# A change to a kernel

A Trainium2 kernel in raw Bass. Each change is traced through the code before it is run; then its result is given, and at the end why.

## The inputs

From the reference program:

~~~python
D_MODEL = 1024
BATCH = 1
SEQ = 128
DEPTH = 2
DEC_BATCH = 1
DEC_SEQ = 512
PAST_LEN = 128
GRID_W = 64
MIX_W = D_MODEL
HALF_W = MIX_W // 2
CONV_CH = HALF_W
CONV_K = 31
DIFF_HEADS = 4
DIFF_DH = HALF_W // (2 * DIFF_HEADS)
QK_W = DIFF_HEADS * 2 * DIFF_DH
AX_DIM = DIFF_DH // 2
ROPE_BASE = 10000.0
POOL_WINDOWS = (2, 4, 8, 16)
POOL_CH = HALF_W
POOL_GC = POOL_CH // len(POOL_WINDOWS)
SCONV_CH = HALF_W
SCONV_K = 3
N_GROUPS = 4
EXPERTS_PER_GROUP = 8
N_EXPERTS = N_GROUPS * EXPERTS_PER_GROUP
TOP_K = 2
EXPERT_HIDDEN = D_MODEL // 2
MOE_BLOCK = 128
Q_BLOCK = 128
N_EVEN = (DEPTH + 1) // 2
N_ODD = DEPTH // 2
N_ATTN_LAYERS = N_EVEN
EVEN_IN = 2 * CONV_CH + 3 * QK_W
ODD_IN = POOL_CH + 3 * SCONV_CH
EPS = 1e-6
kernel_name = 'hybrid_prefix_diffusion_step'
~~~

The reference program's inputs, by name, type and shape:

~~~text
x_prompt: float32 [1, 128, 1024]
x_sample: float32 [1, 512, 1024]
cache_k: float32 [1, 1, 128, 4, 2, 64]
cache_v: float32 [1, 1, 128, 4, 128]
c: float32 [1, 1024]
c_ctx: float32 [1024]
w_ada: float32 [2, 1024, 6144]
b_ada: float32 [2, 6144]
g_norm1: float32 [2, 1024]
g_norm2: float32 [2, 1024]
g_final: float32 [1024]
w_in_e: float32 [1, 1024, 2560]
conv_a_w: float32 [1, 31, 512]
conv_a_b: float32 [1, 512]
ln_a_g: float32 [1, 512]
ln_a_b: float32 [1, 512]
lam_q1: float32 [1, 64]
lam_k1: float32 [1, 64]
lam_q2: float32 [1, 64]
lam_k2: float32 [1, 64]
subln_g: float32 [1, 128]
w_out_e: float32 [1, 1024, 1024]
w_in_o: float32 [1, 1024, 2048]
pool_w: float32 [1, 4, 128, 128]
pool_scale: float32 [1, 512]
conv_d_w: float32 [1, 3, 512]
w_out_o: float32 [1, 1024, 1024]
w_router_g: float32 [2, 1024, 4]
b_router_g: float32 [2, 4]
w_router_e: float32 [2, 4, 1024, 8]
b_router_e: float32 [2, 4, 8]
w_gate: float32 [2, 32, 1024, 512]
w_up: float32 [2, 32, 1024, 512]
w_down: float32 [2, 32, 512, 1024]
~~~

## The kernel

This version passes the check below. Parts that the changes do not touch are left out, as marked.

~~~python
import math
from contextlib import ExitStack
import numpy as np
import concourse.bass as bass
from concourse import mybir
D, TOK, NT, DC = 1024, 640, 5, 8
NS, NP = 512, 128
HALF, HC = 512, 4
HEADS, DH, PAST = 4, 64, 128
TAPS, GRID_W, AX = 31, 64, 32
NG, EPG = 4, 8
NE = NG * EPG
CAP = 64
OVER = (2 * TOK) // (CAP + 1) + 1
PAIRS = NE // 2
NBLK = NE + OVER
MORE = -(-TOK // CAP) - 1
NOROW = 65536.0
EPS = 1e-6
LAM_INIT = 0.8 - 0.6 * math.exp(-0.3 * 0)
SLOT = 4096
WINDOWS = (2, 4, 8, 16)
def shape_constants():
# ... lines 24 to 36 left out
    square = np.concatenate([np.eye(128, dtype=np.float32), np.ones((128, 128), np.float32), strict, rot,
                             np.cos(ang), np.sin(ang), np.tile(np.array([1, 0, 0, 1], np.float32), (128, 1))], axis=1)
# ... lines 39 to 43 left out
    iotas = np.concatenate([np.arange(NG) - 100, np.arange(EPG) - 100, np.arange(NE), np.tile(np.arange(CAP), 2),
                            np.arange(NBLK), np.arange(OVER), CAP * np.arange(1, MORE + 1)]).astype(np.float32)
    rows = np.zeros((128, 2, 2, NT), np.float32)
# ... lines 47 to 53 left out
def build(nc, a, out):
    f32, i32 = mybir.dt.float32, mybir.dt.int32
    ALU, ACT, AX_X = mybir.AluOpType, mybir.ActivationFunctionType, mybir.AxisListType.X
    SP, PE, DVE, POOL, ACTE = (mybir.EngineType.SP, mybir.EngineType.PE, mybir.EngineType.DVE,
                               mybir.EngineType.Pool, mybir.EngineType.Activation)
    ctx = ExitStack()
    with ctx:
        def sb(name, cols, dt=f32):
            return ctx.enter_context(nc.sbuf_tensor(name, [128, cols], dt))
        X = sb("x_residual", NT * D)[:, :].rearrange("p (t d) -> p t d", t=NT)
        BC = sb("gates_by_token", 4 * D)[:, :].rearrange("p (q c d) -> p q c d", q=2, c=2)
        RING = sb("weight_ring", 6 * SLOT)
        SQ = sb("square_consts", 4 * 128 + 2 * NS + 4)
        ident, ones, strict, rot = (SQ[:, i * 128:(i + 1) * 128] for i in range(4))
        cos, sin = SQ[:, 512:512 + NS], SQ[:, 512 + NS:512 + 2 * NS]
        SEL = [SQ[:, 512 + 2 * NS + 2 * c:514 + 2 * NS + 2 * c] for c in range(2)]
        NIO = NG + EPG + NE + 2 * CAP + NBLK + OVER + MORE
        IO = sb("iotas", NIO)
# ... lines 72 to 76 left out
        ROWN = sb("row_numbers", 21)
        ROWS = ROWN[:, 0:20].rearrange("p (s k t) -> p s k t", s=2, k=2)
        HALFROW = ROWN[:, 20:21]
# ... lines 80 to 83 left out
        conv_bT, ln_gT, ln_bT, pool_sT = (P1[:, 16 + 4 * i:20 + 4 * i] for i in range(4))
        conv_wT = P2[:, 0:124].rearrange("p (t j) -> p t j", t=TAPS)
        sublnT = P2[:, 124:125]
        sconv_wT = P3[:, 0:12].rearrange("p (t j) -> p t j", t=3)
        condT = sb("cond_T", 16)
        MOD = sb("modulation_T", 2 * 32)[:, :].rearrange("p (l s c) -> p l c s", l=2, s=2)
        SC1 = sb("scale1_T", 32)[:, :].rearrange("p (l k s) -> p l k s", l=2, k=8)
        EDG = sb("pool_edges", HC * 16)[:, :].rearrange("p (j e w) -> p j e w", j=HC, e=2)
        BF = mybir.dt.bfloat16
        strict_bf, ones_bf = sb("strict_bf", 128, BF), sb("ones_bf", 128, BF)
        CHB = sb("chosen_bf", NT * NE, BF)
        WR = sb("router_weights", 2 * DC * 36)[:, :].rearrange("p (l k n) -> p l k n", l=2, k=DC)
        BR = sb("router_bias", 72)[:, :].rearrange("p (l n) -> p l n", l=2)
        small = sb("small", 160)
        ssq, rstd = small[:, 0:5], small[:, 5:10]
        lam2, laml, lam_neg = small[:, 10:12], small[:, 12:14], small[:, 14:15]
        eps1 = small[:, 15:16]
        oss, orstd = small[:, 20:40], small[:, 40:60]
        smx, snb, sl, sr = (small[:, 60 + 4 * i:64 + 4 * i].rearrange("p (u c) -> p u c", u=2) for i in range(4))
        sub2 = small[:, 80:81]
        WT1, WT2 = small[:, 90:95], small[:, 95:100]
        IDX = sb("row_index_table", 2 * NBLK, i32)
        NBK = sb("further_blocks", 1 + OVER, i32)
        GI = [sb(f"gather_rows_{i}", 1, i32) for i in range(2)]
        SI = [sb(f"scatter_rows_{i}", 1, i32) for i in range(2)]
        SCR_N = 15872
        SCR = sb("scratch", SCR_N)
        def scr(at, n):
            assert at + n <= SCR_N
            return SCR[:, at:at + n]
        def slot(s):
            return RING[:, s * SLOT:(s + 1) * SLOT]
        free45 = RING[:, 4 * SLOT:6 * SLOT]
        hT = scr(0, DC * TOK).rearrange("p (k t) -> p k t", k=DC)
        XN = free45[:, 0:NT * D].rearrange("p (t d) -> p t d", t=NT)
        GW = BC.rearrange("p q c d -> p (q c d)")
        ACC = GW[:, 2048:4096].rearrange("p (u c n) -> p u c n", u=2, c=2)
        UPW, UOW = 15 * 3 + TOK, 15 + TOK
        LATE = HC * UPW
        INI = [[GW[:, 512 * i:512 * i + 512] for i in range(2)], [free45[:, LATE + 512 * i:LATE + 512 * i + 512] for i in range(2)]]
        MROW, GROW = GW[0:2, 1024:1536], GW[0:2, 1536:2048]
        MALL, PE_BIAS = GW[:, 1024:1536], [GW[:, 1536:2048], scr(5120, 512)]
        qT = scr(5120, HC * TOK).rearrange("p (h t) -> p h t", h=HC)
        kT = scr(7680, HC * TOK).rearrange("p (h t) -> p h t", h=HC)
        V = scr(10240, NT * HALF).rearrange("p (t n) -> p t n", t=NT)
        KC = scr(12800, HALF)
        kcT = scr(13312, HALF).rearrange("p (h t) -> p h t", h=HC)
        VC = scr(13824, HALF)
        GA = scr(14336, TOK)
        SG = scr(14976, TOK)
        AT = scr(14336, 2 * TOK).rearrange("p (u t) -> p u t", u=2)
        LAMV = scr(15616, 4 * DH)
        UP = free45[:, 0:HC * UPW].rearrange("p (j w) -> p j w", j=HC)
        UO = free45[:, HC * UPW:HC * (UPW + UOW)].rearrange("p (j w) -> p j w", j=HC)
        assert HC * (UPW + UOW) + HC * TOK <= 2 * SLOT
        catU = free45[:, HC * (UPW + UOW):HC * (UPW + UOW) + HC * TOK].rearrange("p (j t) -> p j t", j=HC)
        QC, RQ = catU[:, 0, 0:NS], catU[:, 1, 0:NS]
        QZ = free45[:, 0:HC * TOK].rearrange("p (h t) -> p h t", h=HC)
        MU, RS = scr(14336, UOW), scr(14336 + UOW, UOW)
        SQB = [scr(i * UOW, UOW) for i in range(2)]
        PR = scr(0, 4 * TOK).rearrange("p (u c t) -> p u c t", u=2, c=2)
        OR = scr(2560, NT * HALF).rearrange("p (t n) -> p t n", t=NT)
        oT = scr(5120, HC * TOK).rearrange("p (h t) -> p h t", h=HC)
        XPW = 8 * 3 + TOK
        TPW = 3 + TOK
        XP = scr(5120, XPW)
        PS2 = [scr(5800 + 700 * i, XPW) for i in range(2)]
        DP = scr(7200, 2 * TOK).rearrange("p (u t) -> p u t", u=2)
        HD = scr(8480, TOK)
        CG = scr(9120, TOK)
        TP = scr(9760, HC * 650).rearrange("p (j w) -> p j w", j=HC)
        CA = scr(12360, TPW)
        BG = scr(13010, TOK)
        PW = scr(13650, HC * 128).rearrange("p (j e) -> p j e", j=HC)
        CAT = free45[:, 0:DC * TOK].rearrange("p (k t) -> p k t", k=DC)
# ... lines 159 to 161 left out
        TMP = scr(14848, 512)
        XG = [scr(7680 + 512 * i, 512) for i in range(2)]
        XGT = [scr(512 * i, 512) for i in range(2)]
        SIL = [scr(1024 + 256 * i, 256) for i in range(2)]
        HID = [scr(1536 + 256 * i, 256) for i in range(2)]
        HIDT = [scr(2048 + 256 * i, 256) for i in range(2)]
        YR = [scr(2560 + 512 * i, 512) for i in range(2)]
        POSH_AT = 3584
        POSH = scr(POSH_AT, 20 * CAP).rearrange("p (a c) -> p a c", a=10)
        VAL = scr(POSH_AT + 20 * CAP, 20 * NBLK).rearrange("p (s a b) -> p s a b", s=2, a=10)
        EQB = scr(POSH_AT + 20 * CAP + 20 * NBLK, 10 * NBLK).rearrange("p (a b) -> p a b", a=10)
        assert POSH_AT + 20 * CAP + 30 * NBLK <= 7680
        RT = 12800
        YB = [scr(2 * D * i, 2 * D) for i in range(NT)]
        GF = scr(10240, D)
        PB = [ctx.enter_context(nc.psum_tensor(f"psum_pair_{n}", [128, 1024], f32)) for n in "ABCD"]
        A_, B_, C_, D_ = range(4)
        def bank(pair, par, n=512):
            return PB[pair][:, 512 * par:512 * par + n]
        h2_dram = nc.dram_tensor("h2_rows", [2 * TOK, D // 2], f32, kind="Internal").ap()
        mod_dram = nc.dram_tensor("modulation_rows", [2, 2, 6 * D], f32, kind="Internal").ap()
        y_dram = nc.dram_tensor("expert_rows", [4 * TOK, D // 2], f32, kind="Internal").ap()
        h2_whole = h2_dram.rearrange("(r two) d -> r (two d)", two=2)
        sems = {}
        def sig(name, *at):
            key = "_".join([name, *map(str, at)])
            if key not in sems:
                sems[key] = ctx.enter_context(nc.semaphore(key))
            return sems[key]
# ... lines 191 to 193 left out
        def ada(l, c):
            return ("ada", l, c), a["w_ada"][l].rearrange("(k p) n -> p k n", p=128)[:, :, c * 512:(c + 1) * 512]
        def mix(tag, c):
            w = {"in_e": a["w_in_e"], "out_e": a["w_out_e"], "in_o": a["w_in_o"], "out_o": a["w_out_o"]}[tag][0]
            return (tag, c), w.rearrange("(k p) n -> p k n", p=128)[:, :, c * 512:(c + 1) * 512]
# ... lines 199 to 207 left out
        PRODUCTS_AT = {"xc": ((), (4,), (), (5,)), "cg": ((6,), (7,), (8,), (9,)), "bg": ((10,), (11,), (), ())}
        SUMS_AT = {"xc": ((), (), (), (4,)), "cg": ((5,), (6,), (7,), (8,)), "bg": ((9,), (), (10,), (11,))}
        ADA_OPS = 2 * DC
# ... lines 211 to 215 left out
        ON_PE = (1, 3)
        ADA_ORDER = [(0, c) for c in range(12) if c not in ON_PE] + [(1, c) for c in range(12)]
        ADA_NO = {name: n for n, name in enumerate(ADA_ORDER)}
# ... lines 219 to 234 left out
        def page(eng, name):
            s, n = page_at[name]
            eng.wait_ge(slot_full[s], 16 * n)
            return slot(s).rearrange("p (k n) -> p k n", k=DC)
        uses, count = {}, [0] * 4
        def put(pair, *name):
            uses[name] = (pair, count[pair])
            count[pair] += 1
        def put_ab(names):
            for i, n in enumerate(names):
                put(i % 2, *n)
        UNITS = [(t, h) for t in range(4) for h in range(HEADS)] + [(4, h) for h in range(HEADS)]
# ... lines 247 to 260 left out
        VALUES_ORDER = [("v", 0), ("rot", "q", 0), ("rot", "q", 1), ("v", 1), ("rot", "q", 2), ("rot", "q", 3), ("row", 0, 6),
# ... lines 262 to 269 left out
        SUMS_AT_UNIT = {3: ("row", 0, 11), 11: ("adaT", 1, 0), 19: ("adaT", 1, 1)}
# ... lines 271 to 278 left out
        def put_tail(l):
            for t in range(NT):
                put(C_, "out", l, t, 0), put(D_, "out", l, t, 1)
                if t:
                    put((A_, B_)[(t - 1) % 2], "h2T", l, t - 1)
                if l == 0 and t >= 3:
                    put(C_, "adaT", 1, t - 1)
            put((A_, B_)[(NT - 1) % 2], "h2T", l, NT - 1)
            put(D_, "logit", l)
            put(C_, "rank", l), put(D_, "table", l)
# ... lines 289 to 303 left out
        put_tail(1)
        def fill(eng, *name):
            p, n = uses[name]
            if n:
                eng.wait_ge(psum_taken[p], n)
            return PB[p]
        def filled(ins, *name):
            ins.then_inc(psum_ready[uses[name][0]], 1)
        def take(eng, *name):
            p, n = uses[name]
            eng.wait_ge(psum_ready[p], n + 1)
            return PB[p]
        def took(ins, *name):
            ins.then_inc(psum_taken[uses[name][0]], 1)
        def after(eng, *name):
            p, n = uses[name]
            eng.wait_ge(psum_taken[p], n + 1)
        def chain(eng, name):
            s, n = sig(name), [0]
            def link(ins):
                ins.then_inc(s, 1)
                n[0] += 1
                eng.wait_ge(s, n[0])
            return link
        def cond_of(t):
            return 0 if t < 4 else 1
        block = ctx.enter_context(nc.Block())
        @block.sync
        def _(sp):
            sp.wait_ge(sig("cond_loaded"), 32)
            def bias_row(l, c):
                if l == 0 and c in ON_PE:
                    sp.dma_start(PE_BIAS[ON_PE.index(c)][0:1, :], a["b_ada"][l:l + 1, c * 512:(c + 1) * 512]).then_inc(sig("bias_for_pe", ON_PE.index(c)), 16)
                    return
                n = ADA_NO[(l, c)]
                if n >= 2:
                    sp.wait_ge(sig("row_product"), ADA_OPS * (n - 1))
                where = INI[1 if (l, c // 4) == (1, 0) else 0][n % 2]
                sp.dma_start(where[0:1, :], a["b_ada"][l:l + 1, c * 512:(c + 1) * 512]).then_inc(sig("bias_row", n % 2), 16)
            rows = y_dram.rearrange("(t p four) d -> t p (four d)", p=128, four=4)
            def expert_rows(l, t):
                sp.dma_start(YB[t], rows[t]).then_inc(sig("y_back", t), 16)
            for l in range(2):
                for i, (_, name, src, s, before) in enumerate(p for p in plan if p[0] == l):
# ... lines 348 to 351 left out
                    if before == "expert":
                        sp.wait_ge(sig("down_done" if s == 2 else "gate_up_done", 0), NE if s == 3 else NE - 1)
                    elif before is not None:
                        sp.wait_ge(*freed[before])
# ... lines 356 to 369 left out
                def gate_page(w, e):
                    return w[bass.ds(e, 1)].rearrange("a (h p c) n -> p (a h) (c n)", h=2, p=128)
                def gate_slot(s):
                    return slot(s).rearrange("p (h x) -> p h x", h=2)
                def down_page(e):
                    return wd[bass.ds(e, 1)].rearrange("a (h p c) n -> p (a h) (c n)", h=2, p=128)
                def expert(e, par, first):
                    for kind, w in enumerate((wg, wu, wd)):
# ... lines 378 to 383 left out
                        elif kind != 1:
                            sp.wait_ge(sig("gate_up_done" if kind == 0 else "down_done", l), e - 1)
                        if kind < 2:
                            sp.dma_start(gate_slot(s), gate_page(w, e)).then_inc(slot_full[s], 16)
                        else:
                            sp.dma_start(gate_slot(s), down_page(e)).then_inc(slot_full[s], 16)
                expert(0, 0, True)
                expert(1, 1, True)
                with nc.Fori(1, NE // 2, engines=(SP,)) as it:
                    for par in range(2):
# ... lines 394 to 411 left out
        def _(pool):
# ... lines 413 to 416 left out
            def rows_out(l, c):
                after(pool, "row", l, c)
                if c in (8, 9):
                    pool.wait_ge(sig("gain_row"), 16 * (2 * l + c - 7))
                    link(pool.tensor_scalar(MROW, MROW, 1.0, None, ALU.add))
                    link(pool.tensor_tensor(MROW, MROW, GROW, ALU.mult))
                pool.dma_start(mod_dram[l, :, c * 512:(c + 1) * 512], MROW).then_inc(sig("rows_stored"), 16)
# ... lines 424 to 429 left out
            for j in range(HC):
# ... lines 431 to 433 left out
                pool.tensor_tensor(UP[:, j, 30 + NS:30 + TOK], GA[:, NS:], SG[:, NS:], ALU.mult).then_inc(sig("u_ready"), 1)
                if j == 1:
                    rows_out(0, 4)
                    rows_out(0, 5)
            for name, dst in (("q", qT), ("k", kT)):
                for j in range(HC):
                    if (name, j) == ("k", 0):
                        rows_out(0, 6)
                    if (name, j) == ("k", 2):
                        rows_out(0, 7)
                    after(pool, "rot", name, j)
                    pool.tensor_tensor(QC, dst[:, j, 0:NS], cos, ALU.mult)
                    link(pool.tensor_tensor(RQ, RQ, sin, ALU.mult))
                    pool.tensor_tensor(dst[:, j, 0:NS], QC, RQ, ALU.add).then_inc(sig("roped"), 1)
            rows_out(0, 8)
            pool.wait_ge(sig("roped"), 8)
            pool.wait_ge(sig("conv_step", HC - 1), TAPS)
            pool.memset(QZ[0:DH], 0.0)
            link(pool.tensor_copy(QZ[DH:128], qT[DH:128]))
            pool.memset(qT[DH:128], 0.0).then_inc(sig("queries_ready"), 1)
            pool.wait_ge(sig("queries_ready"), 1)
            rows_out(0, 9)
            rows_out(0, 10)
            pool.wait_ge(sig("cat_u"), HC)
            pool.memset(free45[:, LATE:LATE + 1024], 0.0).then_inc(sig("starts_zero"), 1)
            rows_out(0, 11)
            for l in range(2):
                if l == 1:
                    pool.wait_ge(sig("combined", 0), NT)
                    pool.memset(starts, 0.0).then_inc(sig("starts_zero"), 1)
                    for at in (0, 8 + NS, 16 + TOK):
                        pool.memset(XP[:, at:at + 8], 0.0)
                    for at in (0, 1 + NS, 2 + TOK):
                        ins = pool.memset(TP[:, :, at:at + 1], 0.0)
                    ins.then_inc(sig("pads_zero"), 1)
                    for c in range(4, 12):
# ... lines 470 to 474 left out
                def gather(b, par, turns):
                    if turns is not None:
                        pool.wait_ge(sig("x_turned", l), turns)
                        pool.sem_inc(sig("gather_issued"), 1)
                    pool.tensor_copy(GI[par][:, :], IDX[:, bass.ds(b, 1)]).then_inc(sig("gather_rows_set", l), 1)
                    pool.wait_ge(sig("gather_rows_set", l), b + 1)
                    pool.sem_inc(sig("gather_issued"), 1)
                    pool.indirect_dma_start(XG[par], None, h2_dram, bass.IndirectOffsetOnAxis(GI[par][:, :], 0),
                                            bounds_check=2 * TOK - 1, oob_is_err=False).then_inc(gathered[par], 16)
                def scatter(b, par, before):
                    if before is not None:
                        pool.wait_ge(scattered[par], before)
                    pool.sem_inc(sig("scatter_issued"), 1)
                    pool.tensor_copy(SI[par][:, :], IDX[:, bass.ds(b + NBLK, 1)]).then_inc(sig("scatter_rows_set", l), 1)
                    pool.wait_ge(sig("scatter_rows_set", l), b + 1)
                    pool.wait_ge(sig("y_ready", l), b + 1)
                    pool.sem_inc(sig("scatter_issued"), 1)
                    pool.indirect_dma_start(y_dram, bass.IndirectOffsetOnAxis(SI[par][:, :], 0), YR[par], None,
                                            bounds_check=4 * TOK - 1, oob_is_err=False).then_inc(scattered[par], 16)
                gather(0, 0, None)
                gather(1, 1, None)
                gather(2, 0, 1)
                scatter(0, 0, None)
                gather(3, 1, 2)
                scatter(1, 1, None)
                with nc.Fori(1, PAIRS - 1, engines=(POOL,)) as it:
                    for par in range(2):
# ... lines 502 to 529 left out
        def _(act):
# ... lines 531 to 549 left out
            for i, nm in enumerate(("lam_q1", "lam_k1", "lam_q2", "lam_k2")):
                act.dma_start(LAMV[:, i * DH:(i + 1) * DH], a[nm][0].partition_broadcast(128)).then_inc(sig("lam_loaded"), 16)
            def tables_and_caches():
                act.dma_start(IO[:, :], a["const_iotas"].partition_broadcast(128)).then_inc(sig("tables_loaded"), 16)
# ... lines 554 to 564 left out
            def norm_tile(t, junk):
                n = NORM[0]
                NORM[0] += 1
                act.activation(junk, X[:, t, :], ACT.Square, accum_out=ssq[:, t:t + 1]).then_inc(sig("squares_done"), 1)
                act.wait_ge(sig("mean_square"), n + 1)
                act.activation(rstd[:, t:t + 1], rstd[:, t:t + 1], ACT.Sqrt).then_inc(sig("root_done"), 1)
            NORM = [0]
# ... lines 572 to 588 left out
            def first_pages(*pages):
                for c in pages:
                    if c in ON_PE:
                        p = take(act, "row", 0, c)
                        act.wait_ge(sig("starts_zero"), 1)
                        if c != ON_PE[0]:
                            take(act, "adaT", 0, ON_PE[0])
                        took(act.activation(MROW, p[0:2, 0:512], ACT.Copy), "row", 0, c)
                    shift_and_scale(0, [c])
            def shift_and_scale(l, pages):
                for c in pages:
                    p = take(act, "adaT", l, c)
                    took(act.activation(MOD[:, l, 4 * c:4 * c + 4, :], p[:, 0:8].rearrange("p (m s) -> p m s", s=2), ACT.Copy), "adaT", l, c)
            def modulation_row(l, c, n):
                p = take(act, "row", l, c)
                if n:
                    act.wait_ge(sig("rows_stored"), 16 * n)
                if c in (8, 9):
                    act.dma_start(GROW, a["g_norm2"][l, (c - 8) * 512:(c - 7) * 512].partition_broadcast(2)).then_inc(sig("gain_row"), 16)
                took(act.activation(MROW, p[0:2, 0:512], ACT.Copy), "row", l, c)
            def modulation_back(l, what):
                act.wait_ge(sig("rows_stored"), 16 * 8 * (l + 1))
                for q, dst in what:
                    for c in range(2):
                        act.dma_start(dst[:, c], mod_dram[l, c, q * D:(q + 1) * D].partition_broadcast(128)).then_inc(sig("rows_back", q), 16)
            def tail(l):
                def rest(t):
                    act.wait_ge(sig("h2_ready"), NT * l + t + 1)
                    act.dma_start(h2_whole[t * 128:(t + 1) * 128, :], H2[t]).then_inc(sig("h2_stored"), 16)
                    p = take(act, "h2T", l, t)
                    if t >= 2:
                        act.wait_ge(sig("tile_routed"), (NT - 1) * l + t - 1)
                    took(act.activation(H2T[t % 2].rearrange("p k t -> p (k t)"), p[:, :], ACT.Copy), "h2T", l, t)
# ... lines 622 to 637 left out
                def turn(b, par):
                    act.wait_ge(sig("x_turned", l), b + 1)
                    act.activation(XGT[par], bank(A_, par), ACT.Copy).then_inc(sig("x_ready", l), 1)
                def silu(b, par):
                    act.wait_ge(sig("gate_up_done", l), b + 1)
                    act.activation(SIL[par], bank(B_, par, 256), ACT.Silu).then_inc(sig("silu", l), 1)
                def rows_left(b, par, before):
                    act.wait_ge(sig("down_done", l), b + 1)
                    if before is not None:
                        act.wait_ge(sig("scattered", l, par), before)
                    act.activation(YR[par], bank(C_, par), ACT.Copy).then_inc(sig("y_ready", l), 1)
                def body(b, par, last, before):
                    silu(b, par)
                    if not last:
                        turn(b + 1, 1 - par)
                    rows_left(b, par, before)
# ... lines 654 to 675 left out
            def pooled_out(j):
                p = take(act, "pool", j)
                took(act.activation(CAT[:, j, :], p[:, 0:TOK], ACT.Copy, scale=pool_sT[:, j:j + 1]), "pool", j)
# ... lines 679 to 699 left out
            for name in VALUES_ORDER:
# ... lines 701 to 706 left out
                else:
                    if n:
                        act.wait_ge(sig("roped"), n)
                    n += 1
                    took(act.activation(RQ, p[:, 0:NS], ACT.Copy), *name)
# ... lines 712 to 719 left out
            act.wait_ge(sig("eps_ready"), 1)
            act.wait_ge(sig("roped"), 8)
            took(act.activation(RS[:, 0:TOK], p[:, 0:TOK], ACT.Sqrt, bias=eps1, scale=1.0 / HALF), "var")
            modulation_row(0, 9, 5)
# ... lines 724 to 736 left out
            def exps(u):
                w = NS + PAST if UNITS[u][0] < 4 else NP
                for c in range(2):
                    take(act, "s", u, c)
                    act.wait_ge(sig("max_ready"), 2 * u + c + 1)
                    if u >= 2 and c == 0:
                        take(act, "aT", u - 2)
                    took(act.activation(PR[:, u % 2, c, 0:w], PB[uses[("s", u, c)][0]][:, 0:w], ACT.Exp, bias=snb[:, u % 2, c:c + 1],
                                        scale=DH ** -0.5, accum_out=sl[:, u % 2, c:c + 1]), "s", u, c)
            def turned(u):
                w = NS + PAST if UNITS[u][0] < 4 else NP
                p = take(act, "aT", u)
                if u >= 2:
                    take(act, "av", u - 2)
                took(act.activation(AT[:, u % 2, 0:w], p[:, 0:w], ACT.Copy), "aT", u)
            NU = len(UNITS)
# ... lines 753 to 810 left out
            def store(t):
                act.wait_ge(sig("y_final"), t + 1)
                dst = out["y_sample"][0, 128 * t:128 * (t + 1), :] if t < 4 else out["y_prompt"][0]
                act.dma_start(dst, X[:, t, :]).then_inc(sig("outputs_stored"), 16)
# ... lines 815 to 822 left out
        def _(dve):
# ... lines 824 to 847 left out
            def scale1(l):
                for c in range(4):
                    after(dve, "adaT", l, c)
                stt(SC1[:, l], MOD[:, l, 8:16, :], 1.0, g_n1T[:, l, :].unsqueeze(2).broadcast_to([128, DC, 2]),
                    ALU.add, ALU.mult).then_inc(sig("modulated", l), 1)
            NORM = [0]
            def inverse_root(t):
                NORM[0] += 1
                dve.wait_ge(sig("squares_done"), NORM[0])
                ts(rstd[:, t:t + 1], ssq[:, t:t + 1], 1.0 / D, EPS, ALU.mult, ALU.add).then_inc(sig("mean_square"), 1)
                dve.wait_ge(sig("root_done"), NORM[0])
                link(dve.reciprocal(rstd[:, t:t + 1], rstd[:, t:t + 1]))
            def normed(l):
                for t in range(NT):
                    inverse_root(t)
                    ts(XN[:, t, :], X[:, t, :], rstd[:, t:t + 1], None, ALU.mult).then_inc(sig("normed", l), 1)
            def modulated(l):
                for k in range(1, DC, 2):
                    if k == 1:
                        dve.wait_ge(sig("modulated", l), 1)
                    p = take(dve, "hT", l, k)
                    ts(hT[:, k, 0:NS], p[:, 0:NS], SC1[:, l, k, 0:1], MOD[:, l, k, 0:1], ALU.mult, ALU.add)
                    took(ts(hT[:, k, NS:], p[:, NS:TOK], SC1[:, l, k, 1:2], MOD[:, l, k, 1:2], ALU.mult, ALU.add), "hT", l, k)
# ... lines 871 to 888 left out
            def routing(l):
                at = [RT + 25]
                dve.wait_ge(sig("tables_loaded"), 16 * 17)
                def tmp(*shape):
                    n = int(np.prod(shape))
                    v = scr(at[0], n)
                    at[0] += n
                    if len(shape) == 2:
                        v = v.rearrange("p (a b) -> p a b", a=shape[0])
                    if len(shape) == 3:
                        v = v.rearrange("p (a b c) -> p a b c", a=shape[0], b=shape[1])
                    return v
                LG = tmp(NT, 36)
# ... lines 902 to 1006 left out
            def experts(l):
                def body(b, par):
                    dve.wait_ge(sig("silu", l), b + 1)
                    tt(HID[par], PB[B_][:, 512 * par + 256:512 * par + 512], SIL[par], ALU.mult).then_inc(sig("hidden", l), 1)
                    dve.wait_ge(sig("hidden_turned", l), b + 1)
                    dve.tensor_copy(HIDT[par], bank(D_, par, 256)).then_inc(sig("hidden_ready", l), 1)
# ... lines 1013 to 1021 left out
                for t in range(NT):
                    dve.wait_ge(sig("y_first"), NT * l + t + 1)
                    y = YB[t]
                    link(stt(y[:, 0:D], y[:, D:], WT2[:, t:t + 1], y[:, 0:D], ALU.mult, ALU.add))
                    tt(y[:, 0:D], y[:, 0:D], BC[:, 1, cond_of(t)], ALU.mult).then_inc(sig("y_gated"), 1)
            row_products(0, 0)
# ... lines 1028 to 1032 left out
            for i in (1, 2, 3):
                after(dve, "par", i)
            ts(sub2, sublnT, 1.0 - LAM_INIT, None, ALU.mult).then_inc(sig("subln_ready"), 1)
            link(dve.tensor_copy(strict_bf[:, :], strict))
            dve.memset(ones_bf[:, :], 1.0).then_inc(sig("bf_ready"), 1)
# ... lines 1038 to 1045 left out
            for j in range(HC):
                dve.wait_ge(sig("u_ready"), j + 1)
                ts(UO[:, j, :], UP[:, j, 0:UOW], conv_wT[:, 0, j:j + 1], conv_bT[:, j:j + 1], ALU.mult, ALU.add).then_inc(sig("conv_step", j), 1)
                for tap in range(1, TAPS):
                    dve.wait_ge(sig("conv_step", j), tap)
                    stt(UO[:, j, :], UP[:, j, tap:tap + UOW], conv_wT[:, tap, j:j + 1], UO[:, j, :], ALU.mult, ALU.add).then_inc(sig("conv_step", j), 1)
            for c in range(6, 10):
                row_products(0, c)
            row_products(0, 10)
            dve.wait_ge(sig("lam_exps"), 1)
            link(tt(lam_neg, laml[:, 1:2], laml[:, 0:1], ALU.subtract))
            link(ts(lam_neg, lam_neg, -LAM_INIT, None, ALU.add))
            after(dve, "mean")
            for j in range(HC):
                dve.wait_ge(sig("conv_step", j), TAPS)
                tt(UO[:, j, 0:NS], UO[:, j, 0:NS], MU[:, 0:NS], ALU.subtract)
                tt(UO[:, j, 15 + NS:], UO[:, j, 15 + NS:], MU[:, NS:TOK], ALU.subtract).then_inc(sig("centred"), 1)
            after(dve, "var")
            link(dve.reciprocal(RS[:, 0:TOK], RS[:, 0:TOK]))
            dve.wait_ge(sig("centred"), HC)
            dve.wait_ge(sig("conv_squares"), HC)
            for j in range(HC):
                tt(UO[:, j, 0:NS], UO[:, j, 0:NS], RS[:, 0:NS], ALU.mult)
                tt(UO[:, j, 15 + NS:], UO[:, j, 15 + NS:], RS[:, NS:TOK], ALU.mult).then_inc(sig("conv_normed"), 1)
            def maxima(u):
                w = NS + PAST if UNITS[u][0] < 4 else NP
                for c in range(2):
                    p = take(dve, "s", u, c)
                    link(dve.tensor_reduce(smx[:, u % 2, c:c + 1], p[:, 0:w], AX_X, ALU.max))
                    ts(snb[:, u % 2, c:c + 1], smx[:, u % 2, c:c + 1], -DH ** -0.5, None, ALU.mult).then_inc(sig("max_ready"), 1)
            def mixed(u):
                w = NS + PAST if UNITS[u][0] < 4 else NP
                for c in range(2):
                    after(dve, "s", u, c)
                link(dve.reciprocal(sr[:, u % 2, :], sl[:, u % 2, :]))
                link(tt(sr[:, u % 2, 1:2], sr[:, u % 2, 1:2], lam_neg, ALU.mult))
                link(ts(PR[:, u % 2, 1, 0:w], PR[:, u % 2, 1, 0:w], sr[:, u % 2, 1:2], None, ALU.mult))
                stt(PR[:, u % 2, 0, 0:w], PR[:, u % 2, 0, 0:w], sr[:, u % 2, 0:1], PR[:, u % 2, 1, 0:w], ALU.mult, ALU.add).then_inc(sig("a_ready"), 1)
            def heads_out(u):
                t, h = UNITS[u]
                p = take(dve, "av", u)
                took(dve.tensor_copy(OR[:, t, h * 128:(h + 1) * 128], p[:, 0:128]), "av", u)
            NU = len(UNITS)
            for i in range(NU + 2):
                if 1 <= i <= NU:
                    mixed(i - 1)
                if i < NU:
                    maxima(i)
                if i < 2:
                    row_products(0, 11, range(4 * i, 4 * i + 4))
                if 2 <= i < 18:
                    page_no, eighth = divmod(i - 2, 8)
                    row_products(1, page_no, range(eighth, eighth + 1))
                if i >= 2:
                    heads_out(i - 2)
            after(dve, "av", NU - 1)
            sq = PR.rearrange("p u c t -> p (u c t)")
            flat = OR.rearrange("p t n -> p (t n)")
            link(tt(sq, flat, flat, ALU.mult))
            link(dve.tensor_reduce(oss, sq.rearrange("p (u e) -> p u e", e=128), AX_X, ALU.add))
            ts(orstd, oss, 1.0 / 128, EPS, ALU.mult, ALU.add).then_inc(sig("o_mean_square"), 1)
            dve.wait_ge(sig("o_root"), 1)
            link(dve.reciprocal(orstd, orstd))
# ... lines 1109 to 1116 left out
            for j in range(HC):
# ... lines 1118 to 1124 left out
                half = WINDOWS[j] // 2
                for at, m in ((8 - half, NS), (16 + NS - half, NP)):
                    for e, lo in ((0, at), (1, at + m - 8)):
                        ins = tt(src[:, lo:lo + 8], src[:, lo:lo + 8], EDG[:, j, e], ALU.mult)
                link(ins)
                if j >= 2:
                    take(dve, "pool", j - 2)
                stt(DP[:, j % 2, 0:NS], src[:, 8 - half:8 - half + NS], 1.0 / WINDOWS[j], XP[:, 8:8 + NS], ALU.mult, ALU.subtract)
                stt(DP[:, j % 2, NS:], src[:, 16 + NS - half:16 + TOK - half], 1.0 / WINDOWS[j], XP[:, 16 + NS:16 + TOK],
                    ALU.mult, ALU.subtract).then_inc(sig("pooled"), 1)
                for c in PRODUCTS_AT["xc"][j]:
# ... lines 1136 to 1160 left out
            for t in range(NT):
                inverse_root(t)
                stt(X[:, t, :], X[:, t, :], rstd[:, t:t + 1], GF, ALU.mult, ALU.mult).then_inc(sig("y_final"), 1)
        @block.tensor
        def _(pe):
# ... lines 1166 to 1171 left out
            def turned_sums(l, c):
                n = ADA_NO[(l, c)]
                p = fill(pe, "adaT", l, c)
                pe.wait_ge(sig("row_product"), ADA_OPS * (n + 1))
                for m in range(4):
                    for s in range(2):
                        ins = mm(p[:, 2 * m + s:2 * m + s + 1], ACC[:, n % 2, s, m * 128:(m + 1) * 128], ones[:, 0:1], start=True, stop=True)
                filled(ins, "adaT", l, c)
            def row_sums(l, c):
                n = ADA_NO[(l, c)]
                p = fill(pe, "row", l, c)
                pe.wait_ge(sig("row_product"), ADA_OPS * (n + 1))
                for s in range(2):
                    ins = mm(p[0:2, 0:512], SEL[s], ACC[:, n % 2, s], start=(s == 0), stop=(s == 1))
                filled(ins, "row", l, c)
            def first_norm(l):
                pe.wait_ge(sig("normed", l), NT)
                for k in range(DC):
                    p = fill(pe, "hT", l, k)
                    for t in range(NT):
                        ins = pe.transpose(p[:, t * 128:(t + 1) * 128], XN[:, t, k * 128:(k + 1) * 128], ident)
                    filled(ins, "hT", l, k)
                for k in (DC - 2, DC - 1):
                    after(pe, "hT", l, k)
            def project(w, j, *name):
                p = fill(pe, *name)
                for cols in (slice(0, NS), slice(NS, TOK)):
                    for k in range(DC):
                        ins = mm(p[:, cols], w[:, k, j * 128:(j + 1) * 128], hT[:, k, cols], start=(k == 0), stop=(k == DC - 1))
                filled(ins, *name)
                return ins
            def page_used(n=1):
                pe.drain().then_inc(sig("mixer_page_used"), n)
# ... lines 1205 to 1207 left out
                def logits(t):
                    pe.wait_ge(sig("h2_ready"), NT * l + t + 1)
                    p = fill(pe, "h2T", l, t)
                    for k in range(DC):
                        ins = pe.transpose(p[:, k * 128:(k + 1) * 128], H2[t][:, k:D:DC], ident)
                    filled(ins, "h2T", l, t)
                def router_product(t):
                    lg = PB[D_][:, 512:512 + 36 * NT]
                    after(pe, "h2T", l, t)
                    for k in range(DC):
                        ins = mm(lg[:, 36 * t:36 * t + 36], H2T[t % 2][:, k, :], WR[:, l, k, :], start=(k == 0), stop=(k == DC - 1))
                    if t < NT - 1:
                        ins.then_inc(sig("tile_routed"), 1)
                    return ins
# ... lines 1222 to 1256 left out
            def experts(l):
                fulls = moe_base[l][0]
                def turn_rows(b, par, rows, first=False):
                    pe.wait_ge(sig("gathered", l, par), rows)
                    if not first:
                        pe.wait_ge(sig("x_ready", l), b - 1)
                    for c in range(4):
                        ins = pe.transpose(PB[A_][:, 512 * par + c * 128:512 * par + (c + 1) * 128], XG[par][:, c:512:4], ident)
                    ins.then_inc(sig("x_turned", l), 1)
                def gate_up(b, par, first):
                    pe.wait_ge(sig("x_ready", l), b + 1)
                    if not first:
                        pe.wait_ge(sig("hidden", l), b - 1)
                    w = RING[:, 3 * par * SLOT:(3 * par + 2) * SLOT].rearrange("p (u k n) -> p u k n", u=2, k=DC)
                    for k in range(DC):
                        at = (k % 4) * 128 + (k // 4) * CAP
                        for q in range(2):
                            ins = mm(PB[B_][CAP * q:CAP * (q + 1), 512 * par:512 * par + 512].rearrange("p (u n) -> p u n", u=2),
                                     XGT[par][:, at:at + CAP], w[:, :, k, 256 * q:256 * (q + 1)], start=(k == 0), stop=(k == DC - 1))
                    ins.then_inc(sig("gate_up_done", l), 1)
                def turn_hidden(b, par):
                    pe.wait_ge(sig("hidden", l), b + 1)
                    for c in range(2):
                        ins = pe.transpose(PB[D_][:, 512 * par + c * 128:512 * par + (c + 1) * 128], HID[par][:, c:256:2], ident)
                    ins.then_inc(sig("hidden_turned", l), 1)
                def down(b, par, first):
                    pe.wait_ge(sig("hidden_ready", l), b + 1)
                    if not first:
                        pe.wait_ge(sig("y_ready", l), b - 1)
                    wd = slot(3 * par + 2).rearrange("p (j n) -> p j n", j=HC)
                    for j in range(HC):
                        at = (j % 2) * 128 + (j // 2) * CAP
                        for q in range(2):
                            ins = mm(PB[C_][CAP * q:CAP * (q + 1), 512 * par:512 * par + 512], HIDT[par][:, at:at + CAP], wd[:, j, 512 * q:512 * (q + 1)],
                                     start=(j == 0), stop=(j == HC - 1))
                    ins.then_inc(sig("down_done", l), 1)
                def body(b, par, fill_no, first, last, rows):
                    s0 = 3 * par
                    for kind in range(2):
                        pe.wait_ge(slot_full[s0 + kind], fill_no(s0 + kind))
                    gate_up(b, par, first)
                    if not last:
                        turn_rows(b + 1, 1 - par, rows, first and par == 0)
                    turn_hidden(b, par)
                    pe.wait_ge(slot_full[s0 + 2], fill_no(s0 + 2))
                    down(b, par, first)
# ... lines 1303 to 1322 left out
            def feature_parameters():
                pe.wait_ge(sig("params_loaded"), 16 * 8)
                for n, (src, w) in enumerate(((rows1, 32), (rows2, 125), (rows3, 12))):
                    p = fill(pe, "par", n + 1)
                    filled(pe.transpose(p[:, 0:w], src[0:w, :], ident[0:w, 0:w]), "par", n + 1)
            for i, c in enumerate(ON_PE):
# ... lines 1329 to 1337 left out
                after(pe, "row", 0, c)
                p = fill(pe, "adaT", 0, c)
                for m in range(4):
                    ins = mm(p[:, 2 * m:2 * m + 2], MALL[:, m * 128:(m + 1) * 128], ident[:, 0:2], start=True, stop=True)
                filled(ins, "adaT", 0, c)
                if i == 0:
                    feature_parameters()
# ... lines 1345 to 1359 left out
            for name in VALUES_ORDER:
                if name[0] == "row":
                    row_sums(*name[1:])
                elif name[0] == "v":
                    p = fill(pe, *name)
                    for k in range(DC):
                        ins = mm(p[:, 0:HALF], hT[:, k, name[1] * 128:(name[1] + 1) * 128], w[:, k, :], start=(k == 0), stop=(k == DC - 1))
                    filled(ins, *name)
                else:
                    after(pe, *name[1:])
                    p = fill(pe, *name)
                    filled(mm(p[:, 0:NS], rot, {"q": qT, "k": kT}[name[1]][:, name[2], 0:NS], start=True, stop=True), *name)
            page_used()
            p = fill(pe, "mean")
            for cols, src in ((slice(0, NS), slice(0, NS)), (slice(NS, TOK), slice(15 + NS, 15 + TOK))):
                for j in range(HC):
                    pe.wait_ge(sig("conv_step", j), TAPS)
                    ins = mm(p[:, cols], ones, UO[:, j, src], start=(j == 0), stop=(j == HC - 1))
            filled(ins, "mean")
            p = fill(pe, "var")
            for j in range(HC):
                pe.wait_ge(sig("conv_squares"), j + 1)
                mm(p[:, 0:NS], ones, SQB[j % 2][:, 0:NS], start=(j == 0), stop=(j == HC - 1))
                ins = mm(p[:, NS:TOK], ones, SQB[j % 2][:, 15 + NS:15 + TOK], start=(j == 0), stop=(j == HC - 1))
                if j < HC - 1:
                    ins.then_inc(sig("squares_summed"), 1)
            filled(ins, "var")
            row_sums(0, 9)
            pe.wait_ge(sig("cache_loaded"), 32)
            p = fill(pe, "kcT")
            for h in range(HEADS):
                ins = pe.transpose(p[:, h * 128:(h + 1) * 128], KC[:, h * 128:(h + 1) * 128], ident)
            filled(ins, "kcT")
            p = fill(pe, "kout")
            for h in range(HEADS):
                ins = pe.transpose(p[:, h * 128:(h + 1) * 128], kT[:, h, NS:], ident)
            filled(ins, "kout")
            row_sums(0, 10)
            def scores(u):
                t, h = UNITS[u]
                for c in range(2):
                    p = fill(pe, "s", u, c)
                    q = (qT, QZ)[c][:, h, t * 128:(t + 1) * 128]
                    if t < 4:
                        mm(p[:, 0:NS], q, kT[:, h, 0:NS], start=True, stop=True)
                        filled(mm(p[:, NS:NS + PAST], q, kcT[:, h, :], start=True, stop=True), "s", u, c)
                    else:
                        filled(mm(p[:, 0:NP], q, kT[:, h, NS:], start=True, stop=True), "s", u, c)
            def turn(u):
                p = fill(pe, "aT", u)
                pe.wait_ge(sig("a_ready"), u + 1)
                for i in range(5 if UNITS[u][0] < 4 else 1):
                    ins = pe.transpose(p[:, i * 128:(i + 1) * 128], PR[:, u % 2, 0, i * 128:(i + 1) * 128], ident)
                filled(ins, "aT", u)
            def values(u):
                t, h = UNITS[u]
                p = fill(pe, "av", u)
                after(pe, "aT", u)
                hc = slice(h * 128, (h + 1) * 128)
                vs = [V[:, i, hc] for i in range(4)] + [VC[:, hc]] if t < 4 else [V[:, 4, hc]]
                for i, v in enumerate(vs):
                    ins = mm(p[:, 0:128], AT[:, u % 2, i * 128:(i + 1) * 128], v, start=(i == 0), stop=(i == len(vs) - 1))
                filled(ins, "av", u)
            pe.wait_ge(sig("queries_ready"), 1)
            after(pe, "kcT")
            after(pe, "v", NT - 1)
            NU = len(UNITS)
            for i in range(NU + 2):
                if i < NU:
                    scores(i)
                if 1 <= i <= NU:
                    turn(i - 1)
                if i in SUMS_AT_UNIT:
                    kind, l, c = SUMS_AT_UNIT[i]
                    (row_sums if kind == "row" else turned_sums)(l, c)
                if i >= 2:
                    values(i - 2)
            pe.wait_ge(sig("o_normed"), 1)
            for h in range(HEADS):
                p = fill(pe, "oT", h)
                for t in range(NT):
                    ins = pe.transpose(p[:, t * 128:(t + 1) * 128], OR[:, t, h * 128:(h + 1) * 128], ident)
                filled(ins, "oT", h)
            pe.wait_ge(sig("cat_u"), HC)
            for h in range(HEADS):
                after(pe, "oT", h)
            tail(0, "out_e", lambda k: catU[:, k, :] if k < 4 else oT[:, k - 4, :])
            ranks_and_table(0)
            experts(0)
            def pool_map(j):
                p = fill(pe, "pool", j)
                pe.wait_ge(sig("pooled"), j + 1)
                for cols in (slice(0, NS), slice(NS, TOK)):
                    ins = mm(p[:, cols], PW[:, j, :], DP[:, j % 2, cols], start=True, stop=True)
                filled(ins, "pool", j)
            first_norm(1)
            pe.wait_ge(sig("pool_w_loaded"), 16)
# ... lines 1457 to 1485 left out
_INS = ["x_prompt", "x_sample", "cache_k", "cache_v", "c", "c_ctx", "w_ada", "b_ada", "g_norm1", "g_norm2", "g_final",
# ... lines 1487 to 1489 left out
_OUTS = [("y_prompt", (1, 128, 1024)), ("y_sample", (1, 512, 1024)), ("new_cache_k", (1, 1, 128, 4, 2, 64)),
         ("new_cache_v", (1, 1, 128, 4, 128))]
def kernel(**inputs):
# ... lines 1493 to 1496 left out
    for name, value in [(n, inputs[n]) for n in _INS] + list(shape_constants().items()):
        value = np.ascontiguousarray(value)
        arrays[name] = value
        aps[name] = nc.dram_tensor(name, value.shape, mybir.dt.from_np(value.dtype), kind="ExternalInput").ap()
    outs = {n: nc.dram_tensor(n, s, mybir.dt.float32, kind="ExternalOutput").ap() for n, s in _OUTS}
# ... lines 1502 to 1505 left out
~~~

## The check

Each version is built for the chip and then run in the instruction-level simulator with its race detector on. The run must end, and the outputs must be finite and agree with the reference within bounds. A version can fail by a data race, a semaphore race, a deadlock, NaN or inf, wrong values, a read of memory that it has not written, or a refusal by the build. The simulator fills memory that was never written with NaN and refuses most reads of bytes that still belong to an earlier tile. The race detector takes semaphore waits and drains, with what follows from them, as order. Queue order serves between TensorE's matmuls and transposes, except in the row-tile case below; on another engine it does not order a compute instruction's write after an earlier compute instruction's read, whatever the distance. It also counts as data races, when nothing orders them, two engines on one PSUM bank and 32-partition quadrant, reads included; two matmuls from different row tiles of one tiling mode into one bank and quadrant; and two Pool instructions in which different Q7 cores both read or both write the same 16 partitions, the cores being counted from each operand's start partition. A wait on an engine's compute instruction covers its earlier compute instructions. Most reads of SBUF or PSUM bytes last written under another tensor's name are refused, padding included.

## Change 1, to the kernel above

~~~diff
--- before.py
+++ after.py
@@ -138,7 +138,6 @@
         assert HC * (UPW + UOW) + HC * TOK <= 2 * SLOT
         catU = free45[:, HC * (UPW + UOW):HC * (UPW + UOW) + HC * TOK].rearrange("p (j t) -> p j t", j=HC)
         QC, RQ = catU[:, 0, 0:NS], catU[:, 1, 0:NS]
-        QZ = free45[:, 0:HC * TOK].rearrange("p (h t) -> p h t", h=HC)
         MU, RS = scr(14336, UOW), scr(14336 + UOW, UOW)
         SQB = [scr(i * UOW, UOW) for i in range(2)]
         PR = scr(0, 4 * TOK).rearrange("p (u c t) -> p u c t", u=2, c=2)
@@ -446,12 +445,6 @@
                     link(pool.tensor_tensor(RQ, RQ, sin, ALU.mult))
                     pool.tensor_tensor(dst[:, j, 0:NS], QC, RQ, ALU.add).then_inc(sig("roped"), 1)
             rows_out(0, 8)
-            pool.wait_ge(sig("roped"), 8)
-            pool.wait_ge(sig("conv_step", HC - 1), TAPS)
-            pool.memset(QZ[0:DH], 0.0)
-            link(pool.tensor_copy(QZ[DH:128], qT[DH:128]))
-            pool.memset(qT[DH:128], 0.0).then_inc(sig("queries_ready"), 1)
-            pool.wait_ge(sig("queries_ready"), 1)
             rows_out(0, 9)
             rows_out(0, 10)
             pool.wait_ge(sig("cat_u"), HC)
@@ -1077,14 +1070,15 @@
                 w = NS + PAST if UNITS[u][0] < 4 else NP
                 for c in range(2):
                     after(dve, "s", u, c)
+                if u >= 2:
+                    after(dve, "av", u - 2)
                 link(dve.reciprocal(sr[:, u % 2, :], sl[:, u % 2, :]))
-                link(tt(sr[:, u % 2, 1:2], sr[:, u % 2, 1:2], lam_neg, ALU.mult))
-                link(ts(PR[:, u % 2, 1, 0:w], PR[:, u % 2, 1, 0:w], sr[:, u % 2, 1:2], None, ALU.mult))
-                stt(PR[:, u % 2, 0, 0:w], PR[:, u % 2, 0, 0:w], sr[:, u % 2, 0:1], PR[:, u % 2, 1, 0:w], ALU.mult, ALU.add).then_inc(sig("a_ready"), 1)
+                link(stt(sr[:, u % 2, 1:2], sl[:, u % 2, 0:1], lam_neg, sr[:, u % 2, 1:2], ALU.mult, ALU.mult))
+                stt(PR[:, u % 2, 0, 0:w], PR[:, u % 2, 1, 0:w], sr[:, u % 2, 1:2], PR[:, u % 2, 0, 0:w], ALU.mult, ALU.add).then_inc(sig("a_ready"), 1)
             def heads_out(u):
                 t, h = UNITS[u]
                 p = take(dve, "av", u)
-                took(dve.tensor_copy(OR[:, t, h * 128:(h + 1) * 128], p[:, 0:128]), "av", u)
+                took(ts(OR[:, t, h * 128:(h + 1) * 128], p[:, 0:128], sr[:, u % 2, 0:1], None, ALU.mult), "av", u)
             NU = len(UNITS)
             for i in range(NU + 2):
                 if 1 <= i <= NU:
@@ -1397,14 +1391,17 @@
             row_sums(0, 10)
             def scores(u):
                 t, h = UNITS[u]
-                for c in range(2):
-                    p = fill(pe, "s", u, c)
-                    q = (qT, QZ)[c][:, h, t * 128:(t + 1) * 128]
-                    if t < 4:
-                        mm(p[:, 0:NS], q, kT[:, h, 0:NS], start=True, stop=True)
-                        filled(mm(p[:, NS:NS + PAST], q, kcT[:, h, :], start=True, stop=True), "s", u, c)
-                    else:
-                        filled(mm(p[:, 0:NP], q, kT[:, h, NS:], start=True, stop=True), "s", u, c)
+                ps = [fill(pe, "s", u, c) for c in range(2)]
+                rows = [slice(DH * c, DH * (c + 1)) for c in range(2)]
+                q = [qT[rows[c], h, t * 128:(t + 1) * 128] for c in range(2)]
+                if t < 4:
+                    for c in range(2):
+                        mm(ps[c][:, 0:NS], q[c], kT[rows[c], h, 0:NS], start=True, stop=True)
+                    for c in range(2):
+                        filled(mm(ps[c][:, NS:NS + PAST], q[c], kcT[rows[c], h, :], start=True, stop=True), "s", u, c)
+                else:
+                    for c in range(2):
+                        filled(mm(ps[c][:, 0:NP], q[c], kT[rows[c], h, NS:], start=True, stop=True), "s", u, c)
             def turn(u):
                 p = fill(pe, "aT", u)
                 pe.wait_ge(sig("a_ready"), u + 1)
@@ -1420,7 +1417,7 @@
                 for i, v in enumerate(vs):
                     ins = mm(p[:, 0:128], AT[:, u % 2, i * 128:(i + 1) * 128], v, start=(i == 0), stop=(i == len(vs) - 1))
                 filled(ins, "av", u)
-            pe.wait_ge(sig("queries_ready"), 1)
+            pe.wait_ge(sig("roped"), 8)
             after(pe, "kcT")
             after(pe, "v", NT - 1)
             NU = len(UNITS)
~~~

### Trace

1. The hunks in order.
- Setup: the view `QZ` over `free45[:, 0:2560]` goes.
- Pool: the waits on `roped` 8 and `conv_step` go, with two memsets, one copy, and the `queries_ready` increment and wait.
- DVE `mixed`: adds `after(dve, "av", u - 2)`. Three linked products become one linked `stt` on `sr[...,1:2]` and one `stt` into `PR[:, u % 2, 0]`.
- DVE `heads_out`: a copy becomes a `ts` with scalar `sr[:, u % 2, 0:1]`.
- PE `scores`: both fills come first, then matmuls with K = 64 on partitions 0-63 and 64-127.
- PE before the loop: `queries_ready` becomes `roped` 8.

2. Does anything still use `QZ` or `queries_ready`? In the printed lines `QZ` was used only by Pool and the old `scores`. `queries_ready` was waited on by Pool and by PE, both edited. ACT lines 724-736 and 753-810 are left out and cannot be checked; nothing printed points to another waiter.

3. Did the removed Pool waits order something later? After `rows_out(0, 8)` Pool now goes to `rows_out(0, 9)`. That waits for ("row",0,9) to be taken, and ACT takes it only after `rows_stored` 16*5, so the previous MROW store has finished. `gain_row` guards GROW.
The next wide Pool write is `pool.memset(free45[:, LATE:LATE + 1024], 0.0)`, columns 2740-3763, over UO. It waits for `cat_u` HC. The printed chain is: the mean matmuls read UO, DVE subtracts after the mean is taken, and ACT takes "var". DVE then multiplies by RS and increments `conv_normed`. The ACT lines that turn UO into catU are left out, but the memset's own `cat_u` wait is unchanged.
The dropped `conv_step` wait protected UP from the QZ writes, and those writes are gone.

4. QC and RQ lie inside catU. Could ACT write catU while Pool still reads them? ACT has its own line `act.wait_ge(sig("roped"), 8)` before the "var" square root. The eighth `roped` increment sits on the last add, which reads QC and RQ. That order does not need the removed block.

5. Are qT, kT and kcT complete when PE starts scores? Pool writes `dst[:, j, 0:NS]` eight times with one `roped` each: q 0-3, then k 0-3. `pe.wait_ge(sig("roped"), 8)` covers all eight.
The prompt columns 512-639 come from the evacuation of the projections. Before each "rot", PE runs `after(pe, *name[1:])`, so for q 0 to k 3 the takes are already waited for. `after(pe, "kcT")` covers the cache. Nothing zeroes qT[64:128] any more, which is what the new code needs.

6. Is the mathematics of the scores unchanged? Formerly c=0 used qT with rows 64-127 zero and c=1 used QZ with rows 0-63 zero, so each product contracted one half of the 128 rows. Now c=0 takes `slice(0, 64)` and c=1 `slice(64, 128)` of q, kT and kcT alike. The products are equal, and the zero rows are dropped.

7. Operand legality: both operands of a matmul start at the same partition, 0 or 64. The Trainium skill's TensorE page lets the row position follow the SBUF start partition at 0/32/64/96. The outputs span 128 partitions; columns 0:512 fill one bank and 512:640 lie in the next. The `mm` helper is left out, but it already takes sliced operands with 64 output partitions.

8. Do the two row tiles meet in one bank? Queue order does not serve across row tiles, so the pairs matter. Take u=0: ps[0] gets tile 0 at bank 0, ps[1] gets tile 64 at bank 0, then each gets its bank 1. With different pairs no bank is shared.
The `put` lines for "s" are left out (271-278). If both c used one pair, the second fill would wait for a take of a score not yet written. In units 0-15 each score covers two banks of a pair, and there are four pairs. The printed lines do not settle the assignment.
For reuse by any later u, `fill` waits on `psum_taken`. ACT makes that increment after `psum_ready` and `max_ready`, so PE's write and DVE's read are both finished, whichever row tile comes next.

9. Increments: for c=0 `filled` sits on the 512:640 matmul, which follows both 0:512 matmuls. The Trainium skill's TensorE page says matmuls complete in program order, so one increment covers the earlier ones. In the prompt units (16-19) each c has a single matmul carrying its own increment.

10. `mixed` by hand.
- u=0 (i=1): no av wait. The reciprocal gives sr = (1/sl0, 1/sl1) and is linked. `stt` gives sr1 = sl0*lam_neg/sl1 and is linked. The last gives PR0 = PR1*sr1 + PR0.
- u=2 (i=3): waits for av 0 to be taken, done by `heads_out(0)` at i=2, earlier on the same queue.
- u=19 (i=20): waits for av 17, taken at i=19. No wait points forward, so there is no cycle.

11. Values: `heads_out` multiplies by 1/sl0. The result is sum(PR0*V)/sl0 + lam_neg*sum(PR1*V)/sl1, the old formula. The exponentials are at most 1 after the maximum is subtracted, and each sl is at least about 1, so nothing overflows.

12. Is sr0 still the right one in `heads_out(u)`? It was written in `mixed(u)` at i=u+1 and read at i=u+2. Between them `mixed(u+1)` touches the other parity. `mixed(u+2)` at i=u+3 rewrites it only after `after(dve, "av", u)`, on the very instruction that read it. The write itself was linked, so the scalar is not stale.

13. sl is now read by a second DVE instruction. Could ACT's `exps(u+2)` overwrite `sl[:, u % 2]` too early? It first does `take(act, "aT", u)`. PE makes that after `a_ready` u+1, on the last `stt`, behind both reads of sl. The same chain guards PR slot 1, read by that `stt`. PR slot 0 is read and written elementwise in place.

14. Starting scores earlier: `exps` writes PR at scratch 0-2559, over hT and SQB. PE read those in matmuls ahead of the scores, and the take covers them. AT overlays MU and RS; ACT writes it after aT, which follows `a_ready`, behind DVE's normalisation reads. OR and oT keep their av and later waits.

15. `ts` in `heads_out` has one PSUM tensor, a [128,1] SBUF scalar and an fp32 SBUF output, which VectorE allows. `stt` on sr takes sl and sr tensors with scalar lam_neg, all starting at partition 0.

16. Weighing: no fault was found in the printed code. The riskiest new access is the pair of concurrent row tiles in `scores`. It is closed within a pair by `ps = [fill(pe, "s", u, c) for c in range(2)]`, provided the left-out puts give c=0 and c=1 different pairs. The sr reuse is closed by `after(dve, "av", u - 2)`. The forecast is that the version passes.

Verdict before the run: it passes the check (chance of passing: 84 in 100).

### Result

The version passed the check. It also gave the right result on a Trainium2 chip.

## Why change 1 passed

A near version failed with a data race:

~~~text
RaceCondition: Single-core race (core 0)
WRITE(small) without proper synchronization with prior op READ(small) which is DVE instruction #358, but this WRITE is only synchronized with DVE instructions through #355.
Prior Instruction I-2884 : DVE TensorScalarPtr wait:S[psum_ready_3]>=12 out=[dt.float32@scratch_set+2560:[[15872, 128], [1, 128]]] in=[dt.float32@psum_pair_D_set:[[1024, 128], [1, 128]], dt.float32@small_set+72:[[160, 128], [1, 1]]] op0=AluOpType.mult reverse0=False op1=AluOpType.bypass reverse1=False apply_transpose=False is_tensor_scalar_addr=False is_scalar_tensor_tensor=False is_tensor_tensor_scan=False negate_second_output=False  update:S[psum_taken_3]++1
[cut]
~~~

From that version to this one:

~~~diff
--- before.py
+++ after.py
@@ -1071,4 +1071,6 @@
                 for c in range(2):
                     after(dve, "s", u, c)
+                if u >= 2:
+                    after(dve, "av", u - 2)
                 link(dve.reciprocal(sr[:, u % 2, :], sl[:, u % 2, :]))
                 link(stt(sr[:, u % 2, 1:2], sl[:, u % 2, 0:1], lam_neg, sr[:, u % 2, 1:2], ALU.mult, ALU.mult))
~~~

The easiest place to break is the reuse of `sr[:, u % 2, 0:1]`. `heads_out(u)` now reads it, and `mixed(u + 2)` rewrites the same half with `dve.reciprocal`.

The near version shows this for u = 0. Instruction #358 reads `small` at offset 72, which is `sr` for parity 0 and c = 0, and writes scratch 2560, the start of `OR`. That is `heads_out(0)`. The printed part of the message does not name the writer. It is likely the reciprocal of `mixed(2)`, whose wait for ("s", 2, c) reaches back only to the `max_ready` instructions of `maxima(2)`. `heads_out(0)` is issued after those, so the write is known to follow only through #355.

The two added lines, `if u >= 2:` and `after(dve, "av", u - 2)`, wait for `psum_taken`, which `took` increments on the very multiply that reads `sr`. The rule comes from the check and the message: queue order on DVE does not order a write after an earlier read.

Before the change, `heads_out` was a plain `tensor_copy` that read no `sr`, so this pair did not exist.

A pass also means that the concurrent row tiles of `scores` met in no bank. The `put` lines for "s" are not printed, but with both c in one pair the second `fill` would wait for a take of a score not yet written, so the finished run implies a pair for each c. The chip gave the right result too.

The trace in hindsight. The forecast was right. Step 12 decided it: it found that `mixed(u+2)` rewrites the scalar "only after `after(dve, "av", u)`, on the very instruction that read it". That is the same hazard that the near version's message reports. Step 10 showed that the wait cannot deadlock: at u = 19 it needs av 17, taken at i = 19. One detail is false: step 1 speaks of three linked products, but only the `tt` and the `ts` were linked, and the third, the `stt`, carried `a_ready`. Nothing later rests on it.

Step 8 rested on the left-out `put` lines for the "s" names. The pass settles that doubt for the checker, and the correct chip result agrees with it. Steps 2 and 3 left open unseen ACT lines. The completed run shows that no remaining waiter on `queries_ready` hangs and that the `cat_u` order suffices.

To carry over. When a scale factor kept in a two-deep buffer is moved to a later read, check that its next write on the same Vector queue is behind an explicit drain or a wait from which the completion of that read follows, such as a wait on a semaphore incremented by that read or a later compute instruction of the same engine, since older waits may reach only instructions before it.
